# A change to a kernel

A Trainium2 kernel in Tile. Each change is traced through the code before it is run; then its result is given, and at the end why.

## The inputs

From the reference program:

~~~python
D_MODEL = 1024
BATCH = 1
SEQ = 1024
DEPTH = 1
DEC_BATCH = 8
DEC_SEQ = 1
PAST_LEN = 2048
PAGE_SIZE = 128
HEAD_DIM = 64
ATTN_PATTERNS = ((128, 1), (512, 4), (2048, 16))
N_PATTERNS = len(ATTN_PATTERNS)
ATTN_HG = 8
WIN_KEYS = 128
ATTN_QKV = N_PATTERNS * 3 * ATTN_HG * HEAD_DIM
ATTN_OUT = ATTN_HG * HEAD_DIM
ROPE_THETA = 10000.0
ATTN_SCALE = HEAD_DIM ** -0.5
NEG_INF = -1e30
SSD_INNER = D_MODEL
SSD_HEADDIM = 64
SSD_HEADS = SSD_INNER // SSD_HEADDIM
SSD_GROUPS = 2
SSD_HPG = SSD_HEADS // SSD_GROUPS
SSD_STATE = 128
SSD_CONV = 4
SSD_CONV_DIM = SSD_INNER + 2 * SSD_GROUPS * SSD_STATE
SSD_CHUNK = 128
MIX_IN = ATTN_QKV + SSD_INNER + SSD_CONV_DIM + SSD_HEADS
MIX_OUT = ATTN_OUT + SSD_INNER
FFN_HIDDEN = -(-8 * D_MODEL // (3 * 256)) * 256
NORM_EPS = 1e-6
kernel_name = 'hymba_ssd_dilated_swa_decoder_step'
_first_inputs = setup_inputs
_narrow_inputs = setup_inputs
~~~

The reference program's inputs, by name, type and shape:

~~~text
x_prompt: float32 [1, 1024, 1024]
x_sample: float32 [8, 1, 1024]
cache_kv_w128: float32 [1, 8, 128, 2, 8, 64]
cache_kv_w512: float32 [1, 8, 512, 2, 8, 64]
cache_kv_w2048: float32 [1, 8, 2048, 2, 8, 64]
state_conv: float32 [1, 8, 3, 1536]
state_ssm: float32 [1, 8, 16, 64, 128]
norm_mix_pre: float32 [1, 1024]
norm_mix_post: float32 [1, 1024]
norm_ffn_pre: float32 [1, 1024]
norm_ffn_post: float32 [1, 1024]
w_in: float32 [1, 1024, 7184]
w_out: float32 [1, 1536, 1024]
conv_w: float32 [1, 4, 1536]
conv_b: float32 [1, 1536]
dt_bias: float32 [1, 16]
a_log: float32 [1, 16]
d_skip: float32 [1, 16]
ssd_norm_w: float32 [1, 1024]
w_ffn_in: float32 [1, 1024, 5632]
w_ffn_out: float32 [1, 2816, 1024]
~~~

## The kernel

This version passes the check below. Parts that the changes do not touch are left out, as marked.

~~~python
from contextlib import ExitStack, contextmanager
import numpy as np
import concourse.bass as bass
import concourse.tile as tile
from concourse import mybir
F32 = mybir.dt.float32
F32R = mybir.dt.float32r
AF = mybir.ActivationFunctionType
ALU = mybir.AluOpType
AX = mybir.AxisListType
PSUM = bass.MemoryType.PSUM
DRAM = bass.MemoryType.DRAM
P = 128
D = 1024
S = 1024
NB = 8
T = S + NB
# ... lines 18 to 23 stand in the diff
WIN = (128, 512, 2048)
DIL = (1, 4, 16)
PKW = tuple(min(w, S) for w in WIN)
# ... lines 27 to 32 stand in the diff
PC_CW = PC_NORM + 5 * 8
PC_CB = PC_CW + 48
PC_DS = PC_CB + 12
PC_N = PC_DS + 8
# ... lines 37 to 43 stand in the diff
        yield
        ctr[kind], tc.cur_priority = tc.cur_priority, old
    es = ExitStack()
    def pool(stack, name, bufs=1, space=None, side=None):
        kw = {}
        if space is not None:
            kw["space"] = space
        if side is not None:
            kw["side"] = side
        return stack.enter_context(tc.tile_pool(name=name, bufs=bufs, **kw))
    const = pool(es, "const", side="left")
    rowp = pool(es, "row", 2, side="left")
    actp = pool(es, "act", 16, side="left")
    wrp = pool(es, "wr", 2, side="left")
    whp = pool(es, "wh", 2, side="left")
    wlp = pool(es, "wl", 2, side="left")
    psg = pool(es, "psg", 2, PSUM)
    pss = pool(es, "pss", 2, PSUM)
    psa = pool(es, "psa", 2, PSUM)
    pst = pool(es, "pst", 1, PSUM)
    psn = pool(es, "psn", 1, PSUM)
# ... lines 65 to 67 left out
    def side_ps(name="sp"):
        return pss.tile([P, 512], F32, tag="sp", name=name)
    def att_ps(name="ap"):
        p = {"sps": psa, "nps": psn}.get(name, pst)
        return p.tile([P, 512], F32, tag="ap", name=name)
    copies = []
    for g in range(NG):
        w = WIN[g]
        n = (w - 1) * 1024
        src = a[f"cache{g}"].rearrange("b w c -> b (w c)")
        dst = o[f"skv{g}"].rearrange("b w c -> b (w c)")
        for b in range(NB):
            m = n // 16
            parts = (1, 2, 8)[g]
            for q in range(parts):
                lo, hi = m * q // parts, m * (q + 1) // parts
                copies.append((
                    dst[b, 0:n].rearrange("(e x) -> e x", e=16)[:, lo:hi],
                    src[b, 1024:1024 + n].rearrange("(e x) -> e x", e=16)[:, lo:hi],
                ))
    copies.sort(key=lambda c: c[0].shape[1])
# ... lines 89 to 98 stand in the diff
                              mybir.DependencyInfo(mybir.DependencyClass.Sync, mybir.DependencyReason.DATA),
                              reason="paced")
    ident = const.tile([P, P], F32, name="ident")
    ones = const.tile([P, P], F32, name="ones")
    par = const.tile([P, PC_N], F32, name="par")
    dat = const.tile([P, HP * NB], F32, name="dat")
    epst = const.tile([P, 1], F32, name="epst")
    def nw(which, k):
# ... lines 107 to 114 stand in the diff
            nc.sync.dma_start(out=wr[:, :cols], in_=src)
            nload[0] += 1
# ... lines 117 to 124 stand in the diff
            else:
                nc.gpsimd.tensor_scalar(out=wh[:, :cols], in0=wr[:, :cols], scalar1=1.0, scalar2=0.0,
# ... lines 127 to 135 stand in the diff
                ws = slice(k * P, (k + 1) * P)
# ... lines 137 to 194 stand in the diff
    xs_d = dtile("xs_d", [KT, P, S])
    bc_d = dtile("bc_d", [4, P, S])
    y_d = dtile("y_d", [KT, P, T])
    yg_d = [dtile(f"yg_d{k}", [P, T]) for k in range(KT)]
    cs_d = dtile("cs_d", [8, 16, P])
    bcr_d = dtile("bcr_d", [32, P])
    n_d = [dtile(f"n_d{g}", [S, 512]) for g in range(NG)]
    qd_d = [dtile(f"qd_d{g}", [NB, 512]) for g in range(NG)]
    st_d = [dtile(f"st_d{g}", [S, 16]) for g in range(NG)]
    h_d = [dtile(f"h_d{k}", [P, T]) for k in range(KT)]
    right = ExitStack()
    ac = pool(right, "ac", 1, side="right")
    rope = ExitStack()
    rc = pool(rope, "rc", 1, side="left")
    rawp = pool(rope, "rawp", 2, side="left")
    swpp = pool(rope, "swpp", 2, side="left")
    qrp = pool(right, "qrp", 2, side="right")
# ... lines 212 to 214 left out
    ptp = pool(right, "ptp", 2, side="right")
# ... lines 216 to 229 left out
    left = ExitStack()
# ... lines 231 to 240 left out
    xd = sc.tile([P, 12, NB], F32, name="xd")
    cd_ = sc.tile([P, 12, NB], F32, name="cdc")
    ct_ = sc.tile([P, 12, NB], F32, name="ctc")
    pcv = sc.tile([P, 12, 3], F32, name="pcv")
    with prio("w"):
# ... lines 246 to 250 left out
    def cw(m, j):
        c = PC_CW + m * 4 + j
        return par[:, c:c + 1]
    for m in range(12):
        xb = swpp.tile([P, 3 + T], F32, tag="swp", name="xb")
        with prio("evac"):
            nc.gpsimd.memset(xb[:, 0:3], 0.0)
# ... lines 258 to 271 stand in the diff
            nc.sync.dma_start(out=xs_d[m] if m < 8 else bc_d[m - 8], in_=cv[:, :S])
    with prio("side"):
        nc.sync.dma_start(out=o["pconv"], in_=pcv)
        wv = par[:, PC_CW:PC_CW + 48].rearrange("p (m j) -> p m j", j=4)
        bv = par[:, PC_CB:PC_CB + 12]
        def bc8(x):
            return x.unsqueeze(2).to_broadcast([P, 12, NB])
        nc.vector.tensor_tensor(out=cd_, in0=cst[:, :, :, 0], in1=bc8(wv[:, :, 0]), op=ALU.mult)
        nc.vector.tensor_tensor(out=cd_, in0=cd_, in1=bc8(bv), op=ALU.add)
        for j, src in ((1, cst[:, :, :, 1]), (2, cst[:, :, :, 2]), (3, xd)):
            nc.vector.tensor_tensor(out=ct_, in0=src, in1=bc8(wv[:, :, j]), op=ALU.mult)
            nc.vector.tensor_tensor(out=cd_, in0=cd_, in1=ct_, op=ALU.add)
        nc.scalar.activation(out=cd_, in_=cd_, func=AF.Silu)
        for j, src in ((0, cst[:, :, :, 1]), (1, cst[:, :, :, 2]), (2, xd)):
            nc.vector.tensor_copy(cst[:, :, :, j], src)
        nc.sync.dma_start(out=o["sconv"], in_=cst)
    with prio("w"):
        nc.vector.tensor_copy(wdth[:, :, 0:16], wdt)
# ... lines 290 to 296 stand in the diff
                nc.tensor.matmul(ps[:16], wdth[:, k, 0:16], xl[k][:, c0:c1], start=False, stop=(k == KT - 1))
        with prio("evac"):
            scaled(dtT[:, c0:c1], ps[:32], c, rin)
    dps = side_ps("dpsT")
    with prio("side"):
        for t in range(9):
            t0, t1 = t * P, min((t + 1) * P, T)
            nc.tensor.transpose(dps[:t1 - t0, t * 32:(t + 1) * 32], dtT[:, t0:t1], ident[:32, :32])
    dpv = dps[:, 0:288].rearrange("p (t i h) -> p t i h", i=2, h=16)
    def small(name, n=144):
        return sc.tile([P, n], F32, name=name)
    with prio("side"):
# ... lines 309 to 312 left out
        for n, t0, t1 in ((P, 0, 8), (NB, 8, 9)):
# ... lines 314 to 344 left out
        for hf in range(2):
            tp = side_ps("csT")
# ... lines 347 to 353 left out
        for i, src in ((0, dt), (1, s1)):
# ... lines 355 to 370 left out
    def ssm_decode(g, hf):
# ... lines 372 to 380 left out
        for k in range(g * 4, g * 4 + 4):
            hs = sdp.tile([P, 4, P], F32, tag="xdt", name="hs")
# ... lines 383 to 393 left out
    def ssd(c, g):
# ... lines 395 to 431 left out
        yt = sdp.tile([P, 512], F32, tag="yt", name="yt")
# ... lines 433 to 484 left out
    def proj_raw(mt):
        rw = rawp.tile([P, T], F32, tag="raw", name="rw")
        def ev(c, ps, rw=rw):
            c0, c1 = CH[c]
            return scaled(rw[:, c0:c1], ps, c, rin)
        gemm(a["w_in"][mt], 1024, xh, xl, ev)
        return rw
    def do_v(g, hp):
        rw = proj_raw(g * 12 + 8 + hp)
        with prio("side"):
            nc.sync.dma_start(out=o[f"pv{g}"][hp], in_=rw[:, S - PKW[g]:S])
            nc.vector.tensor_copy(dec[2][:, g, hp], rw[:, S:T])
            vt = vtp.tile([P, 8, P], F32, tag="vt", name="vt")
            if g == 2:
                vp = swpp.tile([P, 3 + T], F32, tag="swp", name="vp")
                nc.vector.tensor_copy(pview(vp, g), porder(rw, g))
                rw = vp
            for hf in range(2):
                tp = att_ps("vtp")
# ... lines 504 to 513 stand in the diff
        with prio("side"):
            sw = swpp.tile([P, 3 + T], F32, tag="swp", name="sw")
            for q in range(4):
                s = q ^ 1
                nc.sync.dma_start(out=sw[q * 32:(q + 1) * 32, 0:T], in_=rw[s * 32:(s + 1) * 32, :])
# ... lines 519 to 521 left out
            qr = qp.tile([P, S], F32, tag="qr", name="qr")
            nc.vector.tensor_tensor(out=pview(qr, g), in0=porder(rw, g), in1=porder(sw, g), op=ALU.add)
            nc.vector.tensor_tensor(out=dec[which][:, g, hp], in0=rw[:, S:T], in1=sw[:, S:T], op=ALU.add)
            if which:
                if g == 1:
                    nc.sync.dma_start(out=o["pk1"][hp].rearrange("p (r i) -> p r i", r=4),
                                      in_=qr.rearrange("p (r i) -> p r i", r=4)[:, :, P:2 * P])
                else:
                    nc.sync.dma_start(out=o[f"pk{g}"][hp], in_=qr[:, S - PKW[g]:S])
        return qr
    def attend(g, hp, qr, kr, vt):
        nh = nhp.tile([P, 8, P], F32, tag="nh", name="nh")
        for j in range(8):
# ... lines 535 to 538 left out
            if j % 2 == 0:
                sps = [att_ps("sps") for _ in range(2)]
                for jj in (j, j + 1):
# ... lines 542 to 544 left out
                    for h in range(2):
                        hs = slice(h * 64, (h + 1) * 64)
# ... lines 547 to 550 left out
            for h in range(2):
                i = hp * 2 + h
                c0 = (j % 2) * 2 * P
                nc.vector.tensor_tensor_reduce(out=sm[:, h, :nk], in0=sps[h][:, c0:c0 + nk], in1=msk,
                                               scale=1.0, scalar=0.0, op0=ALU.add, op1=ALU.max,
# ... lines 556 to 563 left out
            tp = att_ps("ptp")
            nb = nk // P
            for h in range(2):
                for b in range(nb):
                    q = h * nb + b
                    nc.tensor.transpose(tp[:, q * P:(q + 1) * P], sm[:, h, b * P:(b + 1) * P], ident)
            pt = ptp.tile([P, 4, P], F32, tag="pt", name="pt")
            dst = pt[:, 0:2 * nb].rearrange("p q t -> p (q t)")
            if j % 2:
                nc.scalar.copy(dst, tp[:, :2 * nk])
            else:
                nc.vector.tensor_copy(dst, tp[:, :2 * nk])
            if j % 4 == 0:
                nps = att_ps("nps")
            for h in range(2):
                for b in range(nb):
# ... lines 580 to 586 stand in the diff
        elif g == 1:
            for m in range(2):
                nc.sync.dma_start(out=n_d[g][:, fs].rearrange("(m i r) f -> m i r f", m=2, r=4)[m],
                                  in_=nh.rearrange("p (r m) f -> m p r f", m=2)[m])
        else:
            for q in range(2):
                nc.sync.dma_start(out=n_d[g][:, fs].rearrange("(i j q) f -> q i j f", j=8, q=2)[q],
                                  in_=nh[q * 64:(q + 1) * 64])
    def pattern(g):
        for hp in range(HP):
            vt = do_v(g, hp)
            qr = do_qk(g, hp, 0)
            kr = do_qk(g, hp, 1)
            with prio("side"):
                attend(g, hp, qr, kr, vt)
        with prio("side"):
# ... lines 603 to 607 left out
            elif g == 1:
                for m in range(2):
                    nc.sync.dma_start(out=st_d[g].rearrange("(m i r) f -> m i r f", m=2, r=4)[m],
                                      in_=stt.rearrange("p (r m) f -> m p r f", m=2)[m])
            else:
                for q in range(2):
                    nc.sync.dma_start(out=st_d[g].rearrange("(i j q) f -> q i j f", j=8, q=2)[q],
# ... lines 615 to 622 stand in the diff
    qbp = pool(dcs, "qbp", 2, side="right")
    with prio("side"):
        bones = dcp.tile([P, 2], F32, name="bones")
        nc.vector.memset(bones, 0.0)
        nc.vector.memset(bones[0:64, 0:1], 1.0)
        nc.vector.memset(bones[64:P, 1:2], 1.0)
        prod = dcp.tile([P, NG, HP * NB], F32, name="prod")
        sal = dcp.tile([32, 2, NG, 129], F32, name="sal")
    def dec_scores(g):
# ... lines 632 to 634 left out
        tp = side_ps("rtp")
        for i in range(3):
            nc.tensor.transpose(tp[:32, i * P:(i + 1) * P], dec[i][:, g].rearrange("p h b -> p (h b)"), ident)
        nc.vector.tensor_copy(rows.rearrange("r i f -> r (i f)"), tp[:32, :3 * P])
        for hp in range(HP):
            hr = slice(hp * NB, (hp + 1) * NB)
            nc.sync.dma_start(out=qd_d[g][:, hp * P:(hp + 1) * P], in_=rows[hr, 0])
            nc.sync.dma_start(
                out=o[f"skv{g}"][:, WIN[g] - 1].rearrange("b (i h f) -> h b i f", i=2, h=HP)[hp],
                in_=rows[hr, 1:3])
        scs = dcp.tile([P, 2, HP, NB], F32, tag="scs", name=f"scs{g}")
        for b in range(NB):
# ... lines 647 to 651 left out
            nc.vector.tensor_reduce(out=scs[:, :, :, b].rearrange("p h x -> p x h"),
                                    in_=kt.rearrange("p (x h d) -> p x h d", x=HP, h=2), op=ALU.add, axis=AX.X)
        stp = side_ps("stp")
        for h in range(2):
            nc.tensor.transpose(stp[:32, h * P:(h + 1) * P], scs[:, h].rearrange("p x b -> p (x b)"), ident)
        nc.tensor.matmul(stp[:32, 2 * P:2 * P + 2], prod[:, g], bones, start=True, stop=True)
        nc.vector.tensor_copy(sal[:, :, g, 0:P], stp[:32, 0:2 * P].rearrange("p (h x) -> p h x", h=2))
# ... lines 659 to 665 stand in the diff
    pattern(2)
    pace[0] = 0
    with prio("side"):
        dec_scores(2)
# ... lines 670 to 674 left out
        nc.vector.tensor_scalar(out=dmx, in0=dmx, scalar1=-SCALE, scalar2=0.0, op0=ALU.mult, op1=ALU.add)
        for h in range(2):
            sv = sal[:, h].rearrange("p g x -> p (g x)")
            nc.scalar.activation(out=sv, in_=sv, func=AF.Exp, scale=SCALE, bias=dmx[:, h:h + 1],
                                 accum_out=dde[:, h:h + 1])
        nc.vector.reciprocal(dde, dde)
        for h in range(2):
            sv = sal[:, h].rearrange("p g x -> p (g x)")
            nc.vector.tensor_scalar(out=sv, in0=sv, scalar1=dde[:, h:h + 1], scalar2=0.0, op0=ALU.mult, op1=ALU.add)
        pnp = side_ps("pnp")
        for g in range(NG):
            pn = dcp.tile([32, 2, 64], F32, name=f"pn{g}")
            nc.vector.tensor_copy(pn, sal[:, :, g, P:P + 1].to_broadcast([32, 2, 64]))
            nc.tensor.matmul(pnp[:, g * 32:(g + 1) * 32], pn.rearrange("p h x -> p (h x)"), ident[0:32, 0:32],
                             start=True, stop=True)
        for g in range(NG):
            for h in range(2):
                q = P + (g * 2 + h) * 32
                nc.tensor.transpose(pnp[:, q:q + 32], sal[:, h, g, 0:P], ident[0:32, 0:32])
        dpt = const.tile([P, NG, 2, 32], F32, name="dpt")
        nc.vector.tensor_copy(dpt.rearrange("p g h x -> p (g h x)"), pnp[:, P:P + 192])
        dnv = const.tile([P, NG, HP * NB], F32, name="dnv")
        nc.vector.tensor_tensor(out=dnv.rearrange("p g x -> p (g x)"), in0=pnp[:, 0:96],
# ... lines 698 to 711 stand in the diff
            nc.sync.dma_start(out=t, in_=st_d[g].rearrange("(n i) f -> i n f", i=P))
            sn.append(t)
        mm = cap.tile([P, 8, 8], F32, name="mm")
        md = cap.tile([P, 8, 8], F32, name="md")
        mt_ = cap.tile([P, 8, 8], F32, name="mt_")
# ... lines 717 to 719 left out
        for g in range(NG):
            t = cap.tile([P, 8, 8], F32, name=f"wg{g}")
            nc.vector.tensor_tensor(out=t, in0=sn[g][:, :, 0:8], in1=mm, op=ALU.subtract)
            nc.scalar.activation(out=t, in_=t, func=AF.Exp, scale=SCALE)
            wg.append(t)
# ... lines 725 to 732 left out
        for n in range(8):
            ns = slice(n * P, (n + 1) * P)
            ts = []
            for g in range(NG):
# ... lines 737 to 739 left out
                e.tensor_tensor(out=t, in0=t, in1=wg[g][:, n].unsqueeze(2).to_broadcast([P, 8, 64]), op=ALU.mult)
                ts.append(t)
            nc.vector.tensor_tensor(out=ts[0], in0=ts[0], in1=ts[1], op=ALU.add)
            nc.vector.tensor_tensor(out=ts[0], in0=ts[0], in1=ts[2], op=ALU.add)
            tp = side_ps("mtp")
            for hp in range(HP):
                nc.tensor.transpose(tp[:, hp * P:(hp + 1) * P],
                                    ts[0][:, 2 * hp:2 * hp + 2].rearrange("p h x -> p (h x)"), ident)
# ... lines 748 to 777 stand in the diff
            c0, c1 = CH[c]
# ... lines 779 to 827 stand in the diff
    def stat(x, first, acc, eng):
        if first:
            nc.scalar.activation(out=acc, in_=x, func=AF.Square)
        else:
# ... lines 832 to 860 stand in the diff
                                               in1=fh[m][:, c0:c1], op0=ALU.mult, op1=ALU.subtract)
            for m in range(KT):
                mv = mix[m][:, c0:c1]
# ... lines 864 to 877 stand in the diff
        hh = hhp.tile([P, T], F32R, tag="hh", name=f"hh{t}")
        hl = hlp.tile([P, T], F32R, tag="hl", name=f"hl{t}")
        hid[t] = (hh, hl)
# ... lines 881 to 893 stand in the diff
                nc.vector.tensor_tensor(out=s, in0=s, in1=u, op=ALU.mult)
                nc.scalar.copy(hh[:, c0:c1], s)
                nc.vector.tensor_tensor(out=hl[:, c0:c1], in0=s, in1=hh[:, c0:c1], op=ALU.subtract)
                next_copy(last)
    def ffn_out(gi):
        t0, t1 = groups[gi]
        hs = [hid[t][0] for t in range(t0, t1)]
        ls = [hid[t][1] for t in range(t0, t1)]
        n = (t1 - t0) * P
        if gi < len(groups) - 1:
            for m in range(KT):
                def ev(c, ps, m=m):
                    c0, c1 = CH[c]
                    if gi == 0:
                        return nc.scalar.copy(fac[m][:, c0:c1], ps)
# ... lines 909 to 941 stand in the diff
        ffn_out(gi)
    while copies:
        d, s = copies.pop()
        nc.sync.dma_start(out=d, in_=s)
    fst.close()
    mst.close()
    left.close()
    es.close()
def tables():
    half = 32
    inv = (np.float32(10000.0) ** (-np.arange(half, dtype=np.float32) / np.float32(half))).astype(np.float32)
    pos = np.concatenate([np.arange(S), np.full(NB, PAST)]).astype(np.float32)
    ang = (pos[None, :] * inv[:, None]).astype(np.float32)
    c, s = np.cos(ang).astype(np.float32), np.sin(ang).astype(np.float32)
    q, k = np.arange(P)[:, None], np.arange(2 * P)[None, :]
# ... lines 957 to 965 left out
def laid_out(inp):
# ... lines 967 to 976 left out
    cols = [f[n][0].reshape(KT, P).T for n in
# ... lines 978 to 995 left out
def outputs(r):
    y = r["yT"].reshape(D, T).T
    res = [np.ascontiguousarray(y[:S]).reshape(1, S, D), np.ascontiguousarray(y[S:]).reshape(NB, 1, D)]
# ... lines 999 to 1024 left out
~~~

## The check

Each version is built for the chip and then run in the instruction-level simulator with its race detector on. The run must end, and the outputs must be finite and agree with the reference within bounds. A version can fail by a data race, a semaphore race, a deadlock, NaN or inf, wrong values, a read of memory that it has not written, or a refusal by the build. The simulator fills memory that was never written with NaN and refuses most reads of bytes that still belong to an earlier tile. Tile gives a tile its slot at its first write; tiles of one tag take their slots in the order in which the code first writes them, while other ready work may be reordered; a deadlock over slots is found when the kernel is built.

## Change 1, to the kernel above

~~~diff
--- before.py
+++ after.py
@@ -18,6 +18,9 @@
 KT = D // P
 CW = T // 3
 CH = [(i * CW, (i + 1) * CW) for i in range(3)]
+CL = [(0, 388), (388, 776), (776, T)]
+LW = 388
+OUT_POOL = ((1, 3, 5), (0, 1, 3, 4, 6, 7), (0, 3, 5))
 HID = 2816
 HT = HID // P
 NG = 3
@@ -27,6 +30,7 @@
 HP = 4
 PAST = 2048
 EPS = 1e-6
+RATE = (0, 0.58)
 NEG = -1e30
 SCALE = 0.125
 PC_NORM = 0
@@ -37,7 +41,7 @@
 MIX_PRE, MIX_POST, FFN_PRE, FFN_POST, SSD_NORM = range(5)
 def trunk(tc, a, o):
     nc = tc.nc
-    ctr = {"evac": 1_000_000, "w": 5_000_000, "side": 10_000_000, "main": 50_000_000}
+    ctr = {"evac": 1_000_000, "w": 5_000_000, "side": 10_000_000, "late": 20_000_000, "main": 50_000_000}
     @contextmanager
     def prio(kind):
         old, tc.cur_priority = tc.cur_priority, ctr[kind]
@@ -89,10 +93,9 @@
     copies.reverse()
     pace = [0, 0]
     def next_copy(ins):
-        if not pace[0]:
-            return
-        pace[1] += 1
-        if copies and pace[1] % pace[0] == 0:
+        pace[1] += pace[0]
+        if copies and pace[1] >= 1:
+            pace[1] -= 1
             d, s = copies.pop()
             dma = nc.sync.dma_start(out=d, in_=s)
             tc.add_manual_dep(dma.ins, ins.ins.name,
@@ -107,8 +110,8 @@
         c = PC_NORM + which * 8 + k
         return par[:, c:c + 1]
     nload = [0]
-    def load_w(src, cols, share=False):
-        with prio("w"):
+    def load_w(src, cols, share=False, kind="w"):
+        with prio(kind):
             wr = wrp.tile([P, 1024], F32, tag="wr", name="wr")
             wh = whp.tile([P, 1024], F32R, tag="wh", name="wh")
             wl = wlp.tile([P, 1024], F32R, tag="wl", name="wl")
@@ -117,8 +120,12 @@
             if nload[0] == 1:
                 for q in range(4):
                     qs = slice(q * 256, (q + 1) * 256)
-                    nc.scalar.copy(wh[:, qs], wr[:, qs])
-                    nc.vector.tensor_tensor(out=wl[:, qs], in0=wr[:, qs], in1=wh[:, qs], op=ALU.subtract)
+                    nc.gpsimd.tensor_scalar(out=wh[:, qs], in0=wr[:, qs], scalar1=1.0, scalar2=0.0, op0=ALU.mult,
+                                            op1=ALU.add)
+                    nc.gpsimd.tensor_tensor(out=wl[:, qs], in0=wr[:, qs], in1=wh[:, qs], op=ALU.subtract)
+            elif share == 2:
+                nc.scalar.copy(wh[:, :cols], wr[:, :cols])
+                nc.gpsimd.tensor_tensor(out=wl[:, :cols], in0=wr[:, :cols], in1=wh[:, :cols], op=ALU.subtract)
             elif share and nload[0] % 2:
                 nc.scalar.copy(wh[:, :cols], wr[:, :cols])
                 nc.vector.tensor_tensor(out=wl[:, :cols], in0=wr[:, :cols], in1=wh[:, :cols], op=ALU.subtract)
@@ -127,9 +134,9 @@
                                         op0=ALU.mult, op1=ALU.add)
                 nc.gpsimd.tensor_tensor(out=wl[:, :cols], in0=wr[:, :cols], in1=wh[:, :cols], op=ALU.subtract)
         return wh, wl
-    def unit(ps, w, hs, ls, c):
+    def unit(ps, w, hs, ls, c, ch=CH):
         wh, wl = w
-        c0, c1 = CH[c]
+        c0, c1 = ch[c]
         n = len(hs)
         with prio("main"):
             for k in range(n):
@@ -137,58 +144,64 @@
                 for j, (x, y) in enumerate(((wh, hs[k]), (wl, hs[k]), (wh, ls[k]))):
                     nc.tensor.matmul(ps, x[:, ws], y[:, c0:c1], start=(k == 0 and j == 0),
                                      stop=(k == n - 1 and j == 2))
-    def gemm(src, cols, hs, ls, evac, cc=(0, 1, 2), share=False, kouter=False):
+    gpools = [psg]
+    ngp = [0]
+    def gps(name="g", cw=CW):
+        q = gpools[ngp[0] % len(gpools)]
+        ngp[0] += 1
+        if q is psg:
+            return q.tile([P, 512], F32, tag="g", name=name)[:, :cw]
+        return q.tile([P, 512], F32, tag="ap", name=name)[:, :cw]
+    def gemm(src, cols, hs, ls, evac, cc=(0, 1, 2), share=False):
         w = load_w(src, cols, share)
-        if kouter:
-            pss_ = [psg.tile([P, CW], F32, tag="g", name="g") for c in cc]
-            n = len(hs)
-            with prio("main"):
-                for k in range(n):
-                    ws = slice(k * P, (k + 1) * P)
-                    for j, (x, y) in enumerate(((w[0], hs[k]), (w[1], hs[k]), (w[0], ls[k]))):
-                        for c in cc:
-                            nc.tensor.matmul(pss_[c], x[:, ws], y[:, CH[c][0]:CH[c][1]],
-                                             start=(k == 0 and j == 0), stop=(k == n - 1 and j == 2))
-            for c in cc:
-                with prio("evac"):
-                    next_copy(evac(c, pss_[c]))
-            return
         for c in cc:
-            ps = psg.tile([P, CW], F32, tag="g", name="g")
+            ps = gps()
             unit(ps, w, hs, ls, c)
             with prio("evac"):
                 next_copy(evac(c, ps))
     def rms(src_ps, dst):
         nc.scalar.activation(out=dst, in_=src_ps, func=AF.Sqrt, bias=epst, scale=1.0 / D)
         nc.vector.reciprocal(dst, dst)
-    nc.sync.dma_start(out=par, in_=a["par"])
-    nc.sync.dma_start(out=ident, in_=a["ident"])
-    nc.vector.memset(ones, 1.0)
-    nc.vector.memset(epst, EPS)
+    with prio("evac"):
+        nc.vector.memset(epst, EPS)
+        nc.scalar.activation(out=epst, in_=epst, func=AF.Sqrt)
+        nc.vector.memset(epst, EPS)
+        nc.sync.dma_start(out=par, in_=a["par"])
+        nc.vector.memset(ones, 1.0)
+    first = [load_w(a["w_in"][44], 1024, kind="evac")]
     xh = [actp.tile([P, T], F32R, tag="act", name=f"xh{k}") for k in range(KT)]
     xl = [actp.tile([P, T], F32R, tag="act", name=f"xl{k}") for k in range(KT)]
     rin = rowp.tile([P, T], F32, tag="row", name="rin")
-    with prio("evac"), ExitStack() as ps0:
-        xp = pool(ps0, "xp", 2, side="left")
+    with ExitStack() as ps0:
+        xp = pool(ps0, "xp", 3, side="left")
         sp = pool(ps0, "sqp", 3, side="left")
+        xcs = []
         for c, (c0, c1) in enumerate(CH):
             xc = xp.tile([P, KT, CW], F32, tag="xc", name="xc")
+            xcs.append(xc)
+            with prio("evac"):
+                for k in range(KT):
+                    nc.sync.dma_start(out=xc[:, k], in_=a["xT"][k, :, c0:c1])
+                    nc.scalar.activation(out=xh[k][:, c0:c1], in_=xc[:, k], func=AF.Copy, scale=nw(MIX_PRE, k))
+                    nc.vector.scalar_tensor_tensor(out=xl[k][:, c0:c1], in0=xc[:, k], scalar=nw(MIX_PRE, k),
+                                                   in1=xh[k][:, c0:c1], op0=ALU.mult, op1=ALU.subtract)
+            if c == 0:
+                first.append(load_w(a["w_in"][45], 1024, kind="evac"))
+        for c, (c0, c1) in enumerate(CH):
             acc = sp.tile([P, CW], F32, tag="acc", name="acc0")
-            for k in range(KT):
-                nc.sync.dma_start(out=xc[:, k], in_=a["xT"][k, :, c0:c1])
-                nc.scalar.activation(out=xh[k][:, c0:c1], in_=xc[:, k], func=AF.Copy, scale=nw(MIX_PRE, k))
-                nc.vector.scalar_tensor_tensor(out=xl[k][:, c0:c1], in0=xc[:, k], scalar=nw(MIX_PRE, k),
-                                               in1=xh[k][:, c0:c1], op0=ALU.mult, op1=ALU.subtract)
-            for k in range(KT):
-                if k == 0:
-                    nc.scalar.activation(out=acc, in_=xc[:, k], func=AF.Square)
-                else:
-                    sq = sp.tile([P, CW], F32, tag="sq", name="sq")
-                    nc.scalar.activation(out=sq, in_=xc[:, k], func=AF.Square)
-                    nc.gpsimd.tensor_tensor(out=acc, in0=acc, in1=sq, op=ALU.add)
-            ssq = side_ps("ssq")
-            nc.tensor.matmul(ssq[:, :CW], ones, acc, start=True, stop=True)
-            rms(ssq[:, :CW], rin[:, c0:c1])
+            with prio("w"):
+                for k in range(KT):
+                    if k == 0:
+                        nc.scalar.activation(out=acc, in_=xcs[c][:, k], func=AF.Square)
+                    else:
+                        sq = sp.tile([P, CW], F32, tag=f"sq{c % 2}", name="sq")
+                        nc.scalar.activation(out=sq, in_=xcs[c][:, k], func=AF.Square)
+                        (nc.vector if c == 1 else nc.gpsimd).tensor_tensor(out=acc, in0=acc, in1=sq, op=ALU.add)
+                ssq = side_ps("ssq")
+                nc.tensor.matmul(ssq[:, :CW], ones, acc, start=True, stop=True)
+                rms(ssq[:, :CW], rin[:, c0:c1])
+    with prio("w"):
+        nc.sync.dma_start(out=ident, in_=a["ident"])
     def scaled(dst, ps, c, r):
         c0, c1 = CH[c]
         return nc.vector.tensor_tensor(out=dst, in0=ps, in1=r[:dst.shape[0], c0:c1], op=ALU.mult)
@@ -258,14 +271,28 @@
         def ev(c, ps, xb=xb):
             c0, c1 = CH[c]
             return scaled(xb[:, 3 + c0:3 + c1], ps, c, rin)
-        gemm(a["w_in"][44 + m], 1024, xh, xl, ev)
+        if m == 0:
+            gpools.extend((psa, psa, pst, psn))
+            begun = {}
+            for c in range(3):
+                for q in range(2):
+                    begun[q, c] = gps()
+                    unit(begun[q, c], first[q], xh, xl, c)
+            del gpools[1:]
+            ngp[0] = 0
+        if m < 2:
+            with prio("evac"):
+                for c in range(3):
+                    ev(c, begun[m, c])
+        else:
+            gemm(a["w_in"][44 + m], 1024, xh, xl, ev)
         with prio("side"):
             cv = rawp.tile([P, T], F32, tag="raw", name="cv")
             nc.scalar.activation(out=cv[:, :S], in_=xb[:, 0:S], func=AF.Identity, scale=cw(m, 0),
                                  bias=par[:, PC_CB + m:PC_CB + m + 1])
             for j in range(1, 4):
-                nc.vector.scalar_tensor_tensor(out=cv[:, :S], in0=xb[:, j:j + S], scalar=cw(m, j), in1=cv[:, :S],
-                                               op0=ALU.mult, op1=ALU.add)
+                (nc.gpsimd if m == 1 else nc.vector).scalar_tensor_tensor(
+                    out=cv[:, :S], in0=xb[:, j:j + S], scalar=cw(m, j), in1=cv[:, :S], op0=ALU.mult, op1=ALU.add)
             nc.vector.tensor_copy(xd[:, m], xb[:, 3 + S:3 + T])
             nc.vector.tensor_copy(pcv[:, m], xb[:, S:S + 3])
             nc.scalar.activation(out=cv[:, :S], in_=cv[:, :S], func=AF.Silu)
@@ -290,7 +317,7 @@
         nc.vector.tensor_tensor(out=wdth[:, :, 16:32], in0=wdt, in1=wdth[:, :, 0:16], op=ALU.subtract)
     dtT = rawp.tile([32, T], F32, tag="raw", name="dtT")
     for c, (c0, c1) in enumerate(CH):
-        ps = psg.tile([P, CW], F32, tag="g", name="dps")
+        ps = gps("dps")
         with prio("main"):
             for k in range(KT):
                 nc.tensor.matmul(ps[:32], wdth[:, k], xh[k][:, c0:c1], start=(k == 0), stop=False)
@@ -504,10 +531,7 @@
                 for q in range(4):
                     nc.tensor.transpose(tp[:, q * P:(q + 1) * P], perm(rw, g, hf * 4 + q), ident)
                 dst = vt[:, hf * 4:hf * 4 + 4].rearrange("p j f -> p (j f)")
-                if hf:
-                    nc.scalar.copy(dst, tp)
-                else:
-                    nc.vector.tensor_copy(dst, tp)
+                nc.scalar.copy(dst, tp)
         return vt
     def do_qk(g, hp, which):
         rw = proj_raw(g * 12 + 4 * which + hp)
@@ -580,7 +604,7 @@
                     nc.tensor.matmul(nps[:, (j % 4) * P + h * 64:(j % 4) * P + (h + 1) * 64], pt[:, h * nb + b],
                                      vt[:, k0 // P + b, h * 64:(h + 1) * 64], start=(b == 0), stop=(b == nb - 1))
             if j % 4 == 3:
-                nc.vector.tensor_copy(nh[:, j - 3:j + 1].rearrange("p j f -> p (j f)"), nps)
+                nc.scalar.copy(nh[:, j - 3:j + 1].rearrange("p j f -> p (j f)"), nps)
         fs = slice(hp * P, (hp + 1) * P)
         if g == 0:
             nc.sync.dma_start(out=n_d[g][:, fs].rearrange("(j i) f -> i j f", i=P), in_=nh)
@@ -615,8 +639,6 @@
                                       in_=stt[q * 64:(q + 1) * 64])
     pattern(0)
     left.close()
-    gst = ExitStack()
-    gp = pool(gst, "gp", 2, side="left")
     dcs = ExitStack()
     dcp = pool(dcs, "dcp", 1, side="right")
     ckp = pool(dcs, "ckp", 3, side="right")
@@ -659,7 +681,7 @@
         nc.vector.tensor_copy(sal[:, :, g, P], stp[:32, 2 * P:2 * P + 2])
     with prio("side"):
         dec_scores(0)
-    pace[0] = 2
+    pace[0] = RATE[0]
     pattern(1)
     with prio("side"):
         dec_scores(1)
@@ -698,14 +720,19 @@
                                 in1=dec[2].rearrange("p g h b -> p (g h b)"), op=ALU.mult)
     dcs.close()
     right.close()
+    rope.close()
+    mst = ExitStack()
+    mixp = pool(mst, "mixp", KT, side="left")
+    gst = ExitStack()
+    gp = pool(gst, "gp", 2, side="left")
     right = ExitStack()
     cap = pool(right, "cap", 1, side="right")
     rst = ExitStack()
     mgp = pool(rst, "mgp", 2, side="right")
-    cvp = pool(rst, "cvp", 6, side="right")
+    cvp = pool(rst, "cvp", 5, side="right")
     ah = cap.tile([P, HP, T], F32R, name="ah")
     al = cap.tile([P, HP, T], F32R, name="al")
-    with prio("side"):
+    with prio("late"):
         sn = []
         for g in range(NG):
             t = cap.tile([P, 8, 16], F32, name=f"sn{g}")
@@ -748,30 +775,40 @@
             tv = tp.rearrange("p (h t) -> p h t", h=HP)
             nc.scalar.copy(ah[:, :, ns], tv)
             nc.vector.tensor_tensor(out=al[:, :, ns], in0=tv, in1=ah[:, :, ns], op=ALU.subtract)
-    with prio("side"):
-        ops = side_ps("ops")
-        opv = ops[:, 0:64].rearrange("p (x h) -> p x h", h=2)
+    with prio("late"):
+        sel = cap.tile([P, NB * NB], F32, name="sel")
+        nc.vector.memset(sel, 0.0)
+        nc.vector.memset(sel[:, 0:NB * NB:NB + 1], 1.0)
+        ops = att_ps("nps")
         for b in range(NB):
             vts = []
             for g in range(NG):
                 vt = cvp.tile([P, 512], F32, tag="cv", name="cvt")
                 nc.sync.dma_start(out=vt, in_=a[f"cache{g}"][b].rearrange("(k r) c -> r k c", r=DIL[g])[0, :, 512:1024])
+                pw = dpt[:, g].rearrange("p h (x b) -> p b x h", b=NB)[:, b].unsqueeze(3)
+                v4 = vt.rearrange("p (x h d) -> p x h d", x=HP, h=2)
+                (nc.gpsimd if g else nc.vector).tensor_tensor(out=v4, in0=v4, in1=pw.to_broadcast([P, HP, 2, 64]),
+                                                              op=ALU.mult)
                 vts.append(vt)
-            for hp in range(HP):
-                for g in range(NG):
-                    nc.tensor.matmul(opv[:, hp * NB + b], vts[g][:, hp * P:(hp + 1) * P], dpt[:, g, :, hp * NB + b],
-                                     start=(g == 0), stop=(g == NG - 1))
-        for h in range(2):
-            hs = slice(h * 64, (h + 1) * 64)
-            nc.vector.tensor_copy(dat[hs], opv[hs, :, h])
-        for g in range(NG):
+            nc.vector.tensor_tensor(out=vts[0], in0=vts[0], in1=vts[1], op=ALU.add)
+            nc.vector.tensor_tensor(out=vts[0], in0=vts[0], in1=vts[2], op=ALU.add)
+            nc.tensor.matmul(ops[:NB], sel[:, b * NB:(b + 1) * NB], vts[0], start=(b == 0), stop=(b == NB - 1))
+        osb = cvp.tile([NB, 512], F32, tag="cv", name="osb")
+        nc.scalar.copy(osb, ops[:NB])
+        otp = att_ps("nps")
+        for hp in range(HP):
+            nc.tensor.transpose(otp[:, hp * NB:(hp + 1) * NB], osb[:, hp * P:(hp + 1) * P], ident[:NB, :NB])
+        nc.vector.tensor_tensor(out=dat, in0=otp[:, 0:HP * NB], in1=dnv[:, 0], op=ALU.add)
+        for g in range(1, NG):
             nc.vector.tensor_tensor(out=dat, in0=dat, in1=dnv[:, g], op=ALU.add)
         dv = dat.rearrange("p (h b) -> p h b", h=HP)
         nc.scalar.copy(ah[:, :, S:T], dv)
         nc.vector.tensor_tensor(out=al[:, :, S:T], in0=dv, in1=ah[:, :, S:T], op=ALU.subtract)
+    rst.close()
     with prio("side"):
         rt = rowp.tile([P, T], F32, tag="row", name="rt")
         acc = gp.tile([P, T], F32, tag="acc", name="acc", bufs=1)
+    yg = []
     for k in range(KT):
         zt = gp.tile([P, T], F32, tag="zt", name="zt")
         def ev(c, ps, zt=zt):
@@ -779,49 +816,76 @@
             return scaled(zt[:, c0:c1], ps, c, rin)
         gemm(a["w_in"][36 + k], 1024, xh, xl, ev)
         with prio("side"):
-            yt = gp.tile([P, T], F32, tag="yt", name="ygt")
+            yt = mixp.tile([P, T], F32, tag="mix", name=f"yg{k}")
             nc.sync.dma_start(out=yt, in_=y_d[k])
+        with prio("evac"):
             nc.scalar.activation(out=zt, in_=zt, func=AF.Silu)
             nc.vector.tensor_tensor(out=yt, in0=yt, in1=zt, op=ALU.mult)
-            nc.sync.dma_start(out=yg_d[k], in_=yt)
+            yg.append(yt)
             if k == 0:
                 nc.scalar.activation(out=acc, in_=yt, func=AF.Square)
             else:
                 nc.scalar.activation(out=zt, in_=yt, func=AF.Square)
-                nc.gpsimd.tensor_tensor(out=acc, in0=acc, in1=zt, op=ALU.add)
-    with prio("evac"):
-        for c, (c0, c1) in enumerate(CH):
-            sp_ = side_ps("sps")
-            nc.tensor.matmul(sp_[:, :CW], ones, acc[:, c0:c1], start=True, stop=True)
-            rms(sp_[:, :CW], rt[:, c0:c1])
-    gst.close()
-    rope.close()
-    rst.close()
-    mst = ExitStack()
-    mixp = pool(mst, "mixp", KT, side="left")
-    nst = ExitStack()
-    np_ = pool(nst, "np", 2, side="left")
-    yrp = pool(nst, "yrp", 2, side="left")
-    ahs = [ah[:, k] for k in range(HP)]
-    als = [al[:, k] for k in range(HP)]
-    mix = [mixp.tile([P, T], F32, tag="mix", name=f"mix{m}") for m in range(KT)]
-    for m in range(KT):
-        def ev(c, ps, m=m):
-            return nc.scalar.copy(mix[m][:, CH[c][0]:CH[c][1]], ps)
-        gemm(a["w_out"][m][:, 0:512], 512, ahs, als, ev)
+                if k < KT - 1:
+                    nc.gpsimd.tensor_tensor(out=acc, in0=acc, in1=zt, op=ALU.add)
     sh, sl = [], []
     with prio("evac"):
         for k in range(KT):
-            y = yrp.tile([P, T], F32, tag="y", name="yr")
-            nc.sync.dma_start(out=y, in_=yg_d[k])
-            nc.vector.tensor_tensor(out=y, in0=y, in1=rt, op=ALU.mult)
             hi = actp.tile([P, T], F32R, tag="act", name=f"sh{k}")
             lo = actp.tile([P, T], F32R, tag="act", name=f"sl{k}")
-            nc.scalar.activation(out=hi, in_=y, func=AF.Copy, scale=nw(SSD_NORM, k))
-            nc.vector.scalar_tensor_tensor(out=lo, in0=y, scalar=nw(SSD_NORM, k), in1=hi, op0=ALU.mult,
+            nc.scalar.activation(out=hi, in_=yg[k], func=AF.Copy, scale=nw(SSD_NORM, k))
+            nc.vector.scalar_tensor_tensor(out=lo, in0=yg[k], scalar=nw(SSD_NORM, k), in1=hi, op0=ALU.mult,
                                            op1=ALU.subtract)
             sh.append(hi)
             sl.append(lo)
+        for c, (c0, c1) in enumerate(CH):
+            sp_ = att_ps("ptp")
+            nc.tensor.matmul(sp_[:, :CW], ones, acc[:, c0:c1], start=True, stop=False)
+            nc.tensor.matmul(sp_[:, :CW], ones, zt[:, c0:c1], start=False, stop=True)
+            rms(sp_[:, :CW], rt[:, c0:c1])
+    gst.close()
+    gpools.append(psa)
+    ngp[0] = 0
+    np_ = pool(mst, "np", 2, side="left")
+    mix = [mixp.tile([P, T], F32, tag="mix", name=f"mix{m}") for m in range(KT)]
+    def ssm_ev(m):
+        return lambda c, ps: scaled(mix[m][:, CH[c][0]:CH[c][1]], ps, c, rt)
+    def ssm_w(m, share=False):
+        return load_w(a["w_out"][m][:, 512:1536], 1024, share)
+    ws = [ssm_w(m) for m in range(2)]
+    pq = [[gps() for c in range(2)] for m in range(2)]
+    with prio("main"):
+        for k in range(KT):
+            for m in range(2):
+                for j in range(3):
+                    for c in range(2):
+                        nc.tensor.matmul(pq[m][c], ws[m][j == 1][:, k * P:(k + 1) * P],
+                                         (sl if j == 2 else sh)[k][:, CH[c][0]:CH[c][1]],
+                                         start=(k == 0 and j == 0), stop=(k == KT - 1 and j == 2))
+    with prio("evac"):
+        for m in range(2):
+            for c in range(2):
+                ssm_ev(m)(c, pq[m][c])
+    for m in range(2, KT):
+        gemm(a["w_out"][m][:, 512:1536], 1024, sh, sl, ssm_ev(m), cc=(0, 1))
+    ahs = [ah[:, k] for k in range(HP)]
+    als = [al[:, k] for k in range(HP)]
+    wrs = pool(right, "wrs", 1, side="right")
+    def load_pair(m, keep):
+        with prio("w"):
+            if keep:
+                wh = wrs.tile([P, 1024], F32R, name=f"wah{m}")
+                wl = wrs.tile([P, 1024], F32R, name=f"wal{m}")
+            else:
+                wh = whp.tile([P, 1024], F32R, tag="wh", name="wh")
+                wl = wlp.tile([P, 1024], F32R, tag="wl", name="wl")
+            wr = wrp.tile([P, 1024], F32, tag="wr", name="wr")
+            nc.sync.dma_start(out=wr.rearrange("p (m x) -> p m x", m=2),
+                              in_=a["w_out"][m:m + 2, :, 0:512].rearrange("m p x -> p m x"))
+            nc.scalar.copy(wh, wr)
+            nc.gpsimd.tensor_tensor(out=wl, in0=wr, in1=wh, op=ALU.subtract)
+        return wh, wl
+    kept = {m: load_pair(m, True) for m in (0, 2)}
     fh = [actp.tile([P, T], F32R, tag="act", name=f"fh{k}") for k in range(KT)]
     fl = [actp.tile([P, T], F32R, tag="act", name=f"fl{k}") for k in range(KT)]
     rf = rowp.tile([P, T], F32, tag="row", name="rf")
@@ -832,29 +896,37 @@
             sq = np_.tile([P, CW], F32, tag="sq", name="sq")
             nc.scalar.activation(out=sq, in_=x, func=AF.Square)
             eng.tensor_tensor(out=acc, in0=acc, in1=sq, op=ALU.add)
-    def finish(acc, dst):
+    def finish(acc, dst, cw=CW):
         sp_ = side_ps("nps")
-        nc.tensor.matmul(sp_[:, :CW], ones, acc, start=True, stop=True)
-        rms(sp_[:, :CW], dst)
+        nc.tensor.matmul(sp_[:, :cw], ones, acc, start=True, stop=True)
+        rms(sp_[:, :cw], dst)
     for c, (c0, c1) in enumerate(CH):
+        if c == 2:
+            for m in range(KT):
+                gemm(a["w_out"][m][:, 512:1536], 1024, sh, sl, ssm_ev(m), cc=(2,), share=True)
         acc = np_.tile([P, CW], F32, tag="nacc", name="nacc")
         for m in range(KT):
             def ev(c, ps, m=m, acc=acc):
                 r = nc.vector.tensor_tensor(out=mix[m][:, c0:c1], in0=mix[m][:, c0:c1], in1=ps, op=ALU.add)
                 stat(mix[m][:, c0:c1], m == 0, acc, nc.vector)
                 return r
-            gemm(a["w_out"][m][:, 512:1536], 1024, sh, sl, ev, cc=(c,), share=True)
+            if m % 2 == 0:
+                pair = kept[m] if m in kept else load_pair(m, False)
+            ps = gps()
+            unit(ps, [x[:, (m % 2) * 512:(m % 2 + 1) * 512] for x in pair], ahs, als, c)
+            with prio("evac"):
+                ev(c, ps)
         with prio("evac"):
             r = np_.tile([P, CW], F32, tag="nr", name="nr")
             finish(acc, r)
             acc = np_.tile([P, CW], F32, tag="nacc", name="nacc2")
             for m in range(KT):
-                if m % 4 == 0:
-                    x = np_.tile([P, 4, CW], F32, tag="xr", name="xr")
-                    nc.sync.dma_start(out=x, in_=a["xT"][m:m + 4, :, c0:c1].rearrange("k p t -> p k t"))
+                if m % 2 == 0:
+                    x = np_.tile([P, 2, CW], F32, tag="xr", name="xr")
+                    nc.sync.dma_start(out=x, in_=a["xT"][m:m + 2, :, c0:c1].rearrange("k p t -> p k t"))
                 mv = mix[m][:, c0:c1]
                 (nc.gpsimd if m % 2 else nc.vector).tensor_tensor(out=mv, in0=mv, in1=r, op=ALU.mult)
-                nc.vector.scalar_tensor_tensor(out=mv, in0=mv, scalar=nw(MIX_POST, m), in1=x[:, m % 4], op0=ALU.mult,
+                nc.vector.scalar_tensor_tensor(out=mv, in0=mv, scalar=nw(MIX_POST, m), in1=x[:, m % 2], op0=ALU.mult,
                                                op1=ALU.add)
                 nc.scalar.activation(out=fh[m][:, c0:c1], in_=mv, func=AF.Copy, scale=nw(FFN_PRE, m))
                 nc.vector.scalar_tensor_tensor(out=fl[m][:, c0:c1], in0=mv, scalar=nw(FFN_PRE, m),
@@ -864,14 +936,12 @@
                 nc.sync.dma_start(out=h_d[m][:, c0:c1], in_=mv)
                 stat(mv, m == 0, acc, nc.gpsimd)
             finish(acc, rf[:, c0:c1])
-    nst.close()
     right.close()
     fst = ExitStack()
     hhp = pool(fst, "hhp", 6, side="right")
     hlp = pool(fst, "hlp", 6, side="right")
     tmp = pool(fst, "tmp", 2, side="right")
-    np_ = pool(fst, "np2", 2, side="right")
-    groups = [(0, 6), (6, 12), (12, 17), (17, 22)]
+    groups = [(0, 6), (6, 12), (12, 18), (18, 22)]
     fac = [mixp.tile([P, T], F32, tag="mix", name=f"fac{m}") for m in range(KT)]
     hid = {}
     def ffn_in(t):
@@ -881,13 +951,13 @@
         wgt = load_w(a["w_fin"][t], 1024)
         wup = load_w(a["w_fin"][HT + t], 1024)
         for c, (c0, c1) in enumerate(CH):
-            pg = psg.tile([P, CW], F32, tag="g", name="pg")
+            pg = gps("pg")
             unit(pg, wgt, fh, fl, c)
-            pu = psg.tile([P, CW], F32, tag="g", name="pu")
+            pu = gps("pu")
             unit(pu, wup, fh, fl, c)
             with prio("evac"):
-                s = tmp.tile([P, CW], F32, tag="s", name="s")
-                u = tmp.tile([P, CW], F32, tag="u", name="u")
+                s = tmp.tile([P, LW], F32, tag="s", name="s")[:, :CW]
+                u = tmp.tile([P, LW], F32, tag="u", name="u")[:, :CW]
                 scaled(s, pg, c, rf)
                 last = nc.scalar.activation(out=s, in_=s, func=AF.Silu)
                 scaled(u, pu, c, rf)
@@ -909,33 +979,57 @@
                     return nc.vector.tensor_tensor(out=fac[m][:, c0:c1], in0=fac[m][:, c0:c1], in1=ps, op=ALU.add)
                 gemm(a["w_fout"][m][:, t0 * P:t1 * P], n, hs, ls, ev)
             return
-        accs = [np_.tile([P, CW], F32, tag="nacc", name="nacc", bufs=3) for _ in CH]
-        def ev(m):
-            def f(c, ps):
-                fv = fac[m][:, CH[c][0]:CH[c][1]]
-                r = nc.vector.tensor_tensor(out=fv, in0=fv, in1=ps, op=ALU.add)
-                stat(fv, m == 0, accs[c], nc.vector)
-                return r
-            return f
-        for m in range(4):
-            gemm(a["w_fout"][m][:, t0 * P:t1 * P], n, hs, ls, ev(m))
-        for c, (c0, c1) in enumerate(CH):
-            for m in range(4, KT):
-                gemm(a["w_fout"][m][:, t0 * P:t1 * P], n, hs, ls, ev(m), cc=(c,), share=True)
+        res = []
+        for m in range(KT):
+            with prio("w"):
+                if m % 2 == 0:
+                    wr = wrp.tile([P, 1024], F32, tag="wr", name="wr")
+                    nc.sync.dma_start(out=wr.rearrange("p (m x) -> p m x", m=2),
+                                      in_=a["w_fout"][m:m + 2, :, t0 * P:t1 * P].rearrange("m p x -> p m x"))
+                wt = actp.tile([P, T], F32R, tag="act", name=f"ow{m}")
+                wh, wl, src = wt[:, 0:n], wt[:, n:2 * n], wr[:, m % 2 * n:(m % 2 + 1) * n]
+                nc.scalar.copy(wh, src)
+                nc.gpsimd.tensor_tensor(out=wl, in0=src, in1=wh, op=ALU.subtract)
+            res.append((wh, wl))
+        hres = []
+        with prio("side"):
+            for m in range(KT):
+                h = actp.tile([P, T], F32, tag="act", name=f"hres{m}")
+                nc.sync.dma_start(out=h, in_=h_d[m])
+                hres.append(h)
+        accs = [np_.tile([P, LW], F32, tag="facc", name="facc", bufs=3) for _ in CL]
+        def ev(m, c, ps):
+            c0, c1 = CL[c]
+            fv, acc = fac[m][:, c0:c1], accs[c][:, :c1 - c0]
+            r = nc.vector.tensor_tensor(out=fv, in0=fv, in1=ps, op=ALU.add)
+            if m == 0:
+                nc.scalar.activation(out=acc, in_=fv, func=AF.Square)
+            else:
+                sq = tmp.tile([P, LW], F32, tag="s", name="fsq")
+                nc.scalar.activation(out=sq[:, :c1 - c0], in_=fv, func=AF.Square)
+                (nc.gpsimd if c == 1 and m < KT - 1 else nc.vector).tensor_tensor(out=acc, in0=acc, in1=sq[:, :c1 - c0],
+                                                                                 op=ALU.add)
+            return r
+        def out_unit(m, c, w):
+            ps = gps(cw=CL[c][1] - CL[c][0])
+            unit(ps, w, hs, ls, c, CL)
             with prio("evac"):
-                r = np_.tile([P, CW], F32, tag="nr", name="nr")
-                finish(accs[c], r)
+                next_copy(ev(m, c, ps))
+        for c, (c0, c1) in enumerate(CL):
+            for m in range(KT):
+                out_unit(m, c, res[m])
+            with prio("evac"):
+                r = tmp.tile([P, LW], F32, tag="u", name="fr")[:, :c1 - c0]
+                finish(accs[c][:, :c1 - c0], r, c1 - c0)
+            with prio("side"):
                 for m in range(KT):
-                    if m % 4 == 0:
-                        x = np_.tile([P, 4, CW], F32, tag="xr", name="xr")
-                        for q in range(4):
-                            nc.sync.dma_start(out=x[:, q], in_=h_d[m + q][:, c0:c1])
+                    e = nc.gpsimd if m in OUT_POOL[c] else nc.vector
                     fv = fac[m][:, c0:c1]
-                    (nc.gpsimd if m % 3 == 2 else nc.vector).tensor_tensor(out=fv, in0=fv, in1=r, op=ALU.mult)
-                    nc.vector.scalar_tensor_tensor(out=fv, in0=fv, scalar=nw(FFN_POST, m), in1=x[:, m % 4],
-                                                   op0=ALU.mult, op1=ALU.add)
+                    e.scalar_tensor_tensor(out=fv, in0=fv, scalar=nw(FFN_POST, m), in1=r, op0=ALU.mult, op1=ALU.mult)
+                    e.tensor_tensor(out=fv, in0=fv, in1=hres[m][:, c0:c1], op=ALU.add)
                     nc.sync.dma_start(out=o["yT"][m, :, c0:c1], in_=fv)
-    pace[0] = 1
+    pace[0] = RATE[1]
+    gpools.extend((pst, psn))
     for gi, (t0, t1) in enumerate(groups):
         for t in range(t0, t1):
             ffn_in(t)
~~~

### Trace

1. The diff, hunk by hunk:
   - Constants `CL`, `LW`, `OUT_POOL`, `RATE`; priority kind "late".
   - `next_copy` becomes fractional.
   - `load_w` gains `kind`, its first load moves to GpSimd, and a `share == 2` arm appears.
   - `unit` takes `ch`; `gps` rotates over PSUM pools; `kouter` goes.
   - Prologue: `epst`, `par`, `first`, three `xc` tiles, tags `sq0`/`sq1`, a later `ident`.
   - `begun` gives m = 0 and 1 six PSUM tiles; the m = 1 conv runs on GpSimd.
   - Two evacuations move to ScalarE.
   - `rope.close()` moves up, `mixp` opens early, `cvp` shrinks to 5.
   - Decode PV uses `sel`, `ops`, `osb`, `otp`.
   - Gated `yg` stays in SBUF; `sh`/`sl` are unnormalised; `rt` is applied in `ssm_ev`.
   - The attention half of `w_out` comes through `load_pair`/`wrs`.
   - The last FFN group uses resident weights, `hres`, and `CL` columns.

2. Prologue. `epst` is memset, square-rooted in place, then memset to EPS again; the program-order dependency leaves EPS for `rms`. `par` is loaded before `nw(MIX_PRE, k)` is read. All three `xc` tiles are live, and the pool has 3 slots. The squares for c=0 and c=2 share tag `sq0`, c=1 takes `sq1`. `ident` is written before the first transpose in code order.

3. `begun`. Are there enough banks? `gpools` is [psg, psa, psa, pst, psn]. Calls 0 to 5 take psg, psa, psa, pst, psn, psg, which is exactly 2+2+1+1 slots. No evacuation precedes the sixth, and none is required. m=0 evacuates `begun[0,c]`, m=1 evacuates `begun[1,c]`. `del gpools[1:]` leaves psg. The m=2 weights need a slot of `first[0]`, freed by matmuls already queued. Nothing waits in a circle.

4. Operand legality. `gps` returns 344 columns of a 512-column fp32 bank; the last stage asks 388, 388 and 1032-776=256, all inside 2 KiB. The new GpSimd ops (among them `scalar_tensor_tensor` on `xb`/`cv` and `fv`/`r`, `tensor_tensor` on `v4`) touch only SBUF. The Trainium skill's PSUM page bars GpSimd from PSUM, and none of these operands is there. The skill does not list `scalar_tensor_tensor` for GpSimd, so a small doubt about the builder stays.

5. Decode PV. `sel[:, 0:64:9]` sets indices 0, 9, ..., 63, so block b has ones in column b. For b=0, 3, 7 the matmul puts the column sum of `vts[0]` in row b and adds zero to the other rows. `start` holds only at b=0, so one group covers the bank. `pw` picks `dpt[:, g, h, x*8+b]` with shape [P,4,2,1], matching `v4` as [P,4,2,64]. `cvp` has 5 slots and each b needs 3, freed by its own adds and matmul; `osb` comes last. `otp` reuses the single psn slot after the ScalarE copy has read `ops`. Its transpose of [8,128] gives [128,8] at `hp*8`, the layout of `dat` and `dnv[:, g]`. All 32 columns read are written.

6. Gated norm. Is the eighth square lost? For k<7 it is added into `acc`; for k=7 it stays in `zt`, and the second matmul `start=False` adds `ones`·`zt`. `zt` is still the last tile and `gst.close()` follows. Scaling by `rt` after the matmul is valid, since `rt` depends on the token alone.
   The `mix` tag: eight `yg` tiles fill eight slots; `mix[0]` waits for `sh[0]`/`sl[0]` and the square, none of which reads `mix`. `sh[0]` waits for an `xh` slot, freed by the last z gemm.

7. The 2x2 start of the SSM product. `pq` takes psg, psa, psg, psa. `ws[m][j == 1]` picks wh, wl, wh for j=0,1,2 against sh, sh, sl, matching `unit`. Each bank gets one `start` at k=0, j=0 and one stop at k=7, j=2. m=2..7 follow for c=0,1.

8. Can `fh` deadlock? At c=0 `fh[0]` needs an `act` slot, all 16 held by `sh`/`sl`, whose last readers are the c=2 gemms later in code. Those gemms need weight slots, psg/psa slots, and evacuation into `mix` columns 688..1032. The c=0 and c=1 attention evacuations need `sq`, `nacc`, `nr`, `xr`; their holders (mix updates, h_d stores, stats) read no `fh`. Only `fh`/`fl` writes are held back, and other ready work may go ahead, so the c=2 gemms release the slots. `rt` stays in its row slot while `rf` takes the slot of `rin`.

9. `load_pair`. wr is viewed as 2x512; `unit` slices half m%2 and uses k<4. `kept` holds m=0 and 2; m=4 and 6 pass through wh/wl, each pair freed after two units. First-write order matches code order around the c=2 gemms.

10. Space, per partition. Common: row 8256 + act 66048 + wr/wh/wl 24576 = 98880; with `mixp` 33024 it is 131904. New `np`: 2752*3 + 5504 + 4704 = 18464. FFN: + hh/hl 49536 + tmp 6272 = 206176. Previously the same phase held 131904 + 20640 + 49536 + 5504 = 207584, with the same const, so this shrinks. Mixer phase: 150368 + printed cap 36352 + wrs 16384 = 203104, also lower. Before `rst.close()`: 131904 + gp 12384 + cap 36352 + cvp 10240 = 190880 plus `mgp`, whose tiles are left out; six [P,8,64] tiles would make 203168. Stacks close in order: gp above mixp, wrs above cap after `rst.close()`.

11. Last FFN group. Group sizes are 6, 6, 6, 4, within 6 hidden slots. n=512, so wh and wl fill 0..1024 of a 1032-column tile. Eight `ow` plus eight `hres` make 16 slots, freed after tile 21's `fh`/`fl` reads. Each `hres[m]` is DMA-filled from `h_d[m]`, whose three column blocks were all written. `fac` columns 0:388 cross the CH border at 344, but both writes are full and tracked. `facc` has 3 buffers; `fsq` and `fr` cycle through 2 slots of s and u, freed by their own readers. With 388 columns `finish(..., c1 - c0)` stays in bounds.

12. Copies. Rate 0 never reaches 1. At 0.58 the second call pops one, and the closing `while copies` issues the rest.

13. Forecast: no step reaches a failure. The riskiest access is the c=0 `fh` write against `sh`/`sl` still wanted at c=2; it is closed by the `cc=(2,)` gemms depending on no `fh`. Remaining doubt is the unseen `mgp` size and the builder's view of the GpSimd operations.

Verdict before the run: it passes the check (chance of passing: 80 in 100).

### Result

The version was refused by the build.

~~~text
ValueError: I-572: Engine Pool is invalid for TensorScalarPtr instruction. Must be DVE. A scalar_tensor_tensor runs only on the Vector engine (DVE), and the compiler refuses the program. Use nc.vector.scalar_tensor_tensor
  line 1116, in kernel: trunk(tc, a, o)
  line 294, in trunk: (nc.gpsimd if m == 1 else nc.vector).scalar_tensor_tensor(
~~~

## Trying a fix

The build refuses a scalar_tensor_tensor issued on Pool: I-572 says this TensorScalarPtr instruction must run on DVE. The traceback points to `(nc.gpsimd if m == 1 else nc.vector).scalar_tensor_tensor(`, which change 1 put in the convolution, so the first such call comes at m = 1. Step 4 only kept a doubt about it. The same slip stands in the last FFN stage, where `e.scalar_tensor_tensor` runs on Pool for every m in `OUT_POOL[c]`. A repair has to put each of these operations on the Vector engine or split it. The convolution returns to Vector, since splitting it on Pool would need a further [P, S] temporary. In the output stage Pool keeps the product with `r` as a plain `tensor_tensor`, and Vector does the scale by `nw(FFN_POST, m)` together with the residual add, so the division by `OUT_POOL` survives.

~~~diff
--- before.py
+++ after.py
@@ -292,5 +292,5 @@
                                  bias=par[:, PC_CB + m:PC_CB + m + 1])
             for j in range(1, 4):
-                (nc.gpsimd if m == 1 else nc.vector).scalar_tensor_tensor(
+                nc.vector.scalar_tensor_tensor(
                     out=cv[:, :S], in0=xb[:, j:j + S], scalar=cw(m, j), in1=cv[:, :S], op0=ALU.mult, op1=ALU.add)
             nc.vector.tensor_copy(xd[:, m], xb[:, 3 + S:3 + T])
@@ -1026,6 +1026,7 @@
                     e = nc.gpsimd if m in OUT_POOL[c] else nc.vector
                     fv = fac[m][:, c0:c1]
-                    e.scalar_tensor_tensor(out=fv, in0=fv, scalar=nw(FFN_POST, m), in1=r, op0=ALU.mult, op1=ALU.mult)
-                    e.tensor_tensor(out=fv, in0=fv, in1=hres[m][:, c0:c1], op=ALU.add)
+                    e.tensor_tensor(out=fv, in0=fv, in1=r, op=ALU.mult)
+                    nc.vector.scalar_tensor_tensor(out=fv, in0=fv, scalar=nw(FFN_POST, m), in1=hres[m][:, c0:c1],
+                                                   op0=ALU.mult, op1=ALU.add)
                     nc.sync.dma_start(out=o["yT"][m, :, c0:c1], in_=fv)
     pace[0] = RATE[1]
~~~

No printed scalar_tensor_tensor remains on Pool. The output value is still fv times r times the norm weight plus `hres[m]`, with only the rounding order changed, and no tile or byte is added. Tile orders the Pool product before the Vector operation on the same `fv`. The refusal came early in the trunk, so a later fault in slots, space or the left-out `mgp` tiles could have been hidden; that is the main remaining risk. Chance of passing: 77 in 100.

The patched version passed the check.

The run confirms that the build accepts both placements and that the outputs agree; the patched version was not run on a chip. No run tested either hunk alone. The patch cures the fault for the check. It gives up the Pool share of the m = 1 convolution and, where `OUT_POOL` picks Pool, its weight scale and residual add, so "the division by `OUT_POOL` survives" holds for the product with `r` alone. No other printed place needs mending.

## Why change 1 failed

The rule comes from the builder: having operands in memory that an engine can reach does not make an instruction legal on that engine. All operands of the convolution are in SBUF, so placement was never at issue. Before the change every printed `scalar_tensor_tensor` was issued on `nc.vector`, which kept these lines legal. At the second site `OUT_POOL` would have selected Pool 3 + 6 + 3 = 12 times.

On a chip. The build refuses this version, so no program exists and nothing reaches a chip.

The trace in hindsight. Step 4 went wrong. It named both GpSimd uses, checked that they "touch only SBUF", and left the opcode as "a small doubt about the builder". Step 13 then carried that doubt into a forecast of a pass.

The printed code gave a strong hint. Even where the neighbouring multiply alternates, as in `(nc.gpsimd if m % 2 else nc.vector).tensor_tensor`, the next line is fixed as `nc.vector.scalar_tensor_tensor`. The patched version returns the output stage to that pattern.

Step 10 also has a false comparison. The new mixer sum of 203104 bytes is right, but "also lower" is not: the same phase before held 131904 + 19264 + 8256 + 36096 = 195520. It is lower than the old FFN phase's 207584.

To carry over. When a change moves an operation to `nc.gpsimd`, including through a selector such as `(nc.gpsimd if ... else nc.vector)`, check that the engine accepts that instruction and not only that its operands avoid PSUM. `scalar_tensor_tensor` must stay on `nc.vector`.
